# Score matrix of the HGRN2 intra-chunk step: shape of its matmuls and of the masked copy out of PSUM

A Trainium2 kernel in Tile, reviewed for correctness before it was run.

## The reference

~~~python
import jax, jax.numpy as jnp
from jax import lax
import numpy as np
D_MODEL = 1024
BATCH = 1
SEQ = 512
DEPTH = 2
N_MIXERS = 2
N_ATT_LAYERS = (DEPTH + 1) // 2
N_HGRN_LAYERS = DEPTH // 2
FOX_HEADS = 16
FOX_HEAD_DIM = D_MODEL // FOX_HEADS
FOX_Q_BLOCK = 128
HGRN_EXPAND = 128
HGRN_HEADS = D_MODEL // HGRN_EXPAND
HGRN_DK = HGRN_EXPAND
HGRN_DV = D_MODEL // HGRN_HEADS
HGRN_CHUNK = 64
FFN_DIM = 2816
CONV_WIDTH = 3
RMS_EPS = 1e-6
kernel_name = "fox_hgrn2_convffn_hybrid"
def rmsnorm(x, g):
    x32 = x.astype(jnp.float32)
    y = x32 * lax.rsqrt(jnp.mean(x32 * x32, axis=-1, keepdims=True) + RMS_EPS)
    return (y * g.astype(jnp.float32)).astype(x.dtype)
def fox_mixer(h, w_in, b_f, w_out):
    B, S, D = h.shape
    H, hd, QB = FOX_HEADS, FOX_HEAD_DIM, FOX_Q_BLOCK
    nqb = S // QB
    proj = h @ w_in
    q, k, v, fl = jnp.split(proj, [D, 2 * D, 3 * D], axis=-1)
    logf = jax.nn.log_sigmoid((fl + b_f).astype(jnp.float32))
    c = jnp.cumsum(logf, axis=1).transpose(0, 2, 1)
    qb = q.reshape(B, nqb, QB, H, hd).transpose(1, 0, 3, 2, 4)
    k = k.reshape(B, S, H, hd).transpose(0, 2, 1, 3)
    v = v.reshape(B, S, H, hd).transpose(0, 2, 1, 3)
    cqb = c.reshape(B, H, nqb, QB).transpose(2, 0, 1, 3)
    starts = jnp.arange(nqb, dtype=jnp.int32) * QB
    s_pos = jnp.arange(S, dtype=jnp.int32)
    scale = 1.0 / np.sqrt(hd)
    def block(args):
        qi, cqi, st = args
        logits = jnp.einsum('bhqd,bhkd->bhqk', qi, k).astype(jnp.float32) * scale
        logits = logits + (cqi[..., :, None] - c[:, :, None, :])
        t_pos = st + jnp.arange(QB, dtype=jnp.int32)
        logits = jnp.where(s_pos[None, :] <= t_pos[:, None], logits, -jnp.inf)
        p = jax.nn.softmax(logits, axis=-1)
        return jnp.einsum('bhqk,bhkd->bhqd', p.astype(v.dtype), v)
    o = lax.map(block, (qb, cqb, starts))
    o = o.transpose(1, 0, 3, 2, 4).reshape(B, S, D)
    return o @ w_out
def hgrn2_mixer(h, w_in, lb, onorm_g, w_out):
    B, S, D = h.shape
    H, Dk, Dv, C = HGRN_HEADS, HGRN_DK, HGRN_DV, HGRN_CHUNK
    nc = S // C
    proj = h @ w_in
    q, fl, i, g = jnp.split(proj, 4, axis=-1)
    q = jax.nn.silu(q).astype(jnp.float32)
    f = lb + (1.0 - lb) * jax.nn.sigmoid(fl.astype(jnp.float32))
    k = 1.0 - f
    logf = jnp.log(f)
    def to_chunks(t, d):
        return t.reshape(B, nc, C, H, d).transpose(0, 3, 1, 2, 4)
    q, k, logf = to_chunks(q, Dk), to_chunks(k, Dk), to_chunks(logf, Dk)
    iv = to_chunks(i.astype(jnp.float32), Dv)
    b = jnp.cumsum(logf, axis=3)
    b_last = b[..., -1:, :]
    q_dec = q * jnp.exp(b)
    k_inv = k * jnp.exp(-b)
    k_state = k * jnp.exp(b_last - b)
    A = jnp.einsum('bhncd,bhnsd->bhncs', q_dec, k_inv)
    causal = jnp.tril(jnp.ones((C, C), dtype=bool))
    A = jnp.where(causal, A, 0.0)
    o_intra = jnp.einsum('bhncs,bhnsv->bhncv', A, iv)
    U = jnp.einsum('bhnsd,bhnsv->bhndv', k_state, iv)
    decay = jnp.exp(b_last[..., 0, :])
    def step(state, xs):
        dec, u = xs
        return dec[..., None] * state + u, state
    s0 = jnp.zeros((B, H, Dk, Dv), jnp.float32)
    _, s_prev = lax.scan(step, s0, (jnp.moveaxis(decay, 2, 0), jnp.moveaxis(U, 2, 0)))
    s_prev = jnp.moveaxis(s_prev, 0, 2)
    o = o_intra + jnp.einsum('bhncd,bhndv->bhncv', q_dec, s_prev)
    o = o.transpose(0, 2, 3, 1, 4).reshape(B, S, H, Dv)
    o = o * lax.rsqrt(jnp.mean(o * o, axis=-1, keepdims=True) + RMS_EPS)
    o = o * onorm_g.astype(jnp.float32).reshape(H, Dv)
    o = o.reshape(B, S, D).astype(h.dtype) * jax.nn.silu(g)
    return o @ w_out
def conv_ffn(h, w_up, conv_w, conv_b, w_down):
    S = h.shape[1]
    u = h @ w_up
    up = jnp.pad(u, ((0, 0), (CONV_WIDTH - 1, 0), (0, 0)))
    y = conv_b
    for j in range(CONV_WIDTH):
        y = y + conv_w[j] * up[:, j:j + S]
    gate, val = jnp.split(y, 2, axis=-1)
    return (jax.nn.silu(gate) * val) @ w_down
def setup_inputs(seed: int = 0) -> dict:
    key = jax.random.key(seed)
    ks = jax.random.split(key, 16)
    D, F = D_MODEL, FFN_DIM
    nrm = lambda k, shape, s: jax.random.normal(k, shape, jnp.float32) * s
    return {
        "x": nrm(ks[0], (BATCH, SEQ, D), 1.0),
        "att_norm_g": 1.0 + nrm(ks[1], (N_ATT_LAYERS, D), 0.02),
        "att_w_in": nrm(ks[2], (N_ATT_LAYERS, D, 3 * D + FOX_HEADS), D ** -0.5),
        "att_b_f": 3.0 + nrm(ks[3], (N_ATT_LAYERS, FOX_HEADS), 0.5),
        "att_w_out": nrm(ks[4], (N_ATT_LAYERS, D, D), D ** -0.5),
        "hgrn_norm_g": 1.0 + nrm(ks[5], (N_HGRN_LAYERS, D), 0.02),
        "hgrn_w_in": nrm(ks[6], (N_HGRN_LAYERS, D, 4 * D), D ** -0.5),
        "hgrn_lb_logits": nrm(ks[7], (DEPTH, D), 0.1),
        "hgrn_onorm_g": 1.0 + nrm(ks[8], (N_HGRN_LAYERS, D), 0.02),
        "hgrn_w_out": nrm(ks[9], (N_HGRN_LAYERS, D, D), D ** -0.5),
        "ffn_norm_g": 1.0 + nrm(ks[10], (DEPTH, D), 0.02),
        "ffn_w_up": nrm(ks[11], (DEPTH, D, 2 * F), D ** -0.5),
        "ffn_conv_w": nrm(ks[12], (DEPTH, CONV_WIDTH, 2 * F), CONV_WIDTH ** -0.5),
        "ffn_conv_b": nrm(ks[13], (DEPTH, 2 * F), 0.02),
        "ffn_w_down": nrm(ks[14], (DEPTH, F, D), F ** -0.5),
        "final_norm_g": 1.0 + nrm(ks[15], (D,), 0.02),
    }
def reference(x, att_norm_g, att_w_in, att_b_f, att_w_out, hgrn_norm_g, hgrn_w_in,
              hgrn_lb_logits, hgrn_onorm_g, hgrn_w_out, ffn_norm_g, ffn_w_up,
              ffn_conv_w, ffn_conv_b, ffn_w_down, final_norm_g):
    sm = jax.nn.softmax(hgrn_lb_logits.astype(jnp.float32), axis=0)
    lower_bounds = jnp.cumsum(sm, axis=0) - sm[0:1]
    for layer in range(DEPTH):
        j = layer // N_MIXERS
        if layer % N_MIXERS == 0:
            x = x + fox_mixer(rmsnorm(x, att_norm_g[j]), att_w_in[j], att_b_f[j], att_w_out[j])
        else:
            x = x + hgrn2_mixer(rmsnorm(x, hgrn_norm_g[j]), hgrn_w_in[j],
                                lower_bounds[layer], hgrn_onorm_g[j], hgrn_w_out[j])
        x = x + conv_ffn(rmsnorm(x, ffn_norm_g[layer]), ffn_w_up[layer], ffn_conv_w[layer],
                         ffn_conv_b[layer], ffn_w_down[layer])
    return rmsnorm(x, final_norm_g)
_first_inputs = setup_inputs
def setup_inputs(seed=0):
    import zlib
    import numpy as np
    out = dict(_first_inputs(seed))
    spreads = {}
    factors = {}
    for name, (base, spread) in spreads.items():
        noise = np.random.default_rng([zlib.crc32(name.encode()), seed]).standard_normal(out[name].shape)
        drawn = base * np.exp(spread * noise) if base else spread * noise
        out[name] = __import__('jax').numpy.asarray(drawn.astype(out[name].dtype))
    for name, factor in factors.items():
        out[name] = (out[name] * factor).astype(out[name].dtype)
    return out
_narrow_inputs = setup_inputs
def setup_inputs(seed=0):
    out = dict(_narrow_inputs(seed))
    wider = {'att_norm_g': 4.7,
     'hgrn_norm_g': 4.32,
     'hgrn_lb_logits': 9.69,
     'hgrn_onorm_g': 7.0,
     'ffn_norm_g': 3.04,
     'final_norm_g': 3.22}
    for name, times in wider.items():
        mean = out[name].mean()
        out[name] = (mean + times * (out[name] - mean)).astype(out[name].dtype)
    return out
_drawn_inputs = setup_inputs
def setup_inputs(seed=0):
    import zlib
    import numpy as np
    out = dict(_drawn_inputs(seed))
    spreads = {}
    factors = {}
    for name, (base, spread) in spreads.items():
        noise = np.random.default_rng([zlib.crc32(name.encode()), seed]).standard_normal(out[name].shape)
        drawn = base * np.exp(spread * noise) if base else spread * noise
        out[name] = __import__('jax').numpy.asarray(drawn.astype(out[name].dtype))
    for name, factor in factors.items():
        out[name] = (out[name] * factor).astype(out[name].dtype)
    return out
~~~

## The kernel before

This version passed the check below.

~~~python
from contextlib import ExitStack
import concourse.bass as bass
import concourse.tile as tile
from concourse import mybir
from concourse.masks import make_identity
from concourse._compat import with_exitstack
F32 = mybir.dt.float32
F32R = mybir.dt.float32r
U32 = mybir.dt.uint32
AF = mybir.ActivationFunctionType
ALU = mybir.AluOpType
AX = mybir.AxisListType
PSUM = bass.MemoryType.PSUM
P = 128
D = 1024
S = 512
NB = D // P
NT = S // P
HEADS = 16
HD = 64
FFN = 2816
NF = FFN // P
HH = 8
EPS = 1e-6
BIG = -1.0e30
G_ATT, G_HGRN, G_FFN, G_FIN, G_ON, G_LB = 0, 1, 2, 4, 5, 6
OFF = (0, 512, 1024, 896)
@with_exitstack
def trunk(ctx, tc, xT, gains, convs, bf, wqkv, wf, wo, wup, wdn, wh, wi, who, out):
    nc = tc.nc
    V, A, PE, G = nc.vector, nc.scalar, nc.tensor, nc.gpsimd
    cpool = ctx.enter_context(tc.tile_pool(name="cpool", bufs=1))
    wpool = ctx.enter_context(tc.tile_pool(name="wpool", bufs=4))
    xgpool = ctx.enter_context(tc.tile_pool(name="xgpool", bufs=1))
    ps = ctx.enter_context(tc.tile_pool(name="ps", bufs=3, space=PSUM))
    def bank(name):
        return ps.tile([P, S], F32, tag="b", name=name)
    def side(name):
        return ps.tile([P, S], F32, tag="s", name=name)
    def lbank(name):
        return ps.tile([P, S], F32, tag="lg", name=name, bufs=2)
    gn = cpool.tile([P, 8, NB], F32, name="gn")
    ident = cpool.tile([P, P], F32, name="ident")
    make_identity(nc, ident)
    ones = cpool.tile([P, P], F32, name="ones")
    G.memset(ones, 1.0)
    epst = cpool.tile([P, 1], F32, name="epst")
    G.memset(epst, EPS)
    def split(dst_h, dst_l, src):
        A.copy(dst_h, src)
        V.tensor_tensor(dst_l, src, dst_h.bitcast(F32), op=ALU.subtract)
    def chunk(ap, n, name):
        raw = wpool.tile([P, 1024], F32, tag="raw", name=f"raw_{name}", bufs=2)
        nc.sync.dma_start(raw[:, :n], ap)
        h = wpool.tile([P, 1024], F32R, tag="wh", name=f"wh_{name}")
        l = wpool.tile([P, 1024], F32R, tag="wl", name=f"wl_{name}")
        split(h[:, :n], l[:, :n], raw[:, :n])
        return h, l
    def flat(ap):
        return ap.rearrange("p a b -> p (a b)")
    def mm3(o, wh_, wl_, xh_, xl_, first, last):
        PE.matmul(o, wh_, xh_, start=first, stop=False)
        PE.matmul(o, wh_, xl_, start=False, stop=False)
        PE.matmul(o, wl_, xh_, start=False, stop=last)
    def proj(ap, xh, xl, name, kb=NB, bank=bank):
        o = bank(f"pj_{name}")
        for k0 in range(0, kb, 8):
            n = min(8, kb - k0)
            h, l = chunk(flat(ap[:, k0:k0 + n, :]), n * P, f"{name}_{k0}")
            for k in range(n):
                kk = k0 + k
                c = slice(k * P, (k + 1) * P)
                mm3(o, h[:, c], l[:, c], xh[kk], xl[kk], kk == 0, kk == kb - 1)
                yield
        return o
    def early(aps, xh, xl, name, *more):
        os_, ws = [], []
        def block(i, k):
            while xl[k] is None:
                yield
            (h, l), c = ws[i][k // 4], slice(k % 4 * P, (k % 4 + 1) * P)
            mm3(os_[i], h[:, c], l[:, c], xh[k], xl[k], k == 0, k == NB - 1)
            yield
        for i in range(3 + len(more)):
            if i < 3:
                os_.append(bank(f"pj_{name}{i}"))
                w = chunk(flat(aps[i]), 1024, f"{name}{i}")
                ws.append([[t[:, :512] for t in w], [t[:, 512:] for t in w]])
            else:
                bk, free = more[i - 3]
                while not free():
                    yield
                os_.append(bk(f"pj_{name}{i}"))
                raw = wpool.tile([P, 1024], F32, tag="raw", name=f"raw_{name}{i}", bufs=2)
                nc.sync.dma_start(raw, flat(aps[i]))
                w = [[xgpool.tile([P, S], F32R, tag=f"{t}{2 * i - 2 + j}", name=f"w{t}_{name}{i}{j}")
                      for t in ("xh", "xl")] for j in range(2)]
                for j in range(2):
                    split(*w[j], raw[:, j * 512:(j + 1) * 512])
                ws.append(w)
            for k in range(NB - 2):
                yield from block(i, k)
        for k in range(NB - 2, NB):
            for i in range(len(ws)):
                yield from block(i, k)
        return os_
    def finish(gen):
        while True:
            try:
                next(gen)
            except StopIteration as e:
                return e.value
    def conduct(main, *sides):
        value, t, alive = None, 0, True
        todo = [[0, g] for g in sides]
        while alive or todo:
            if alive:
                try:
                    next(main)
                except StopIteration as e:
                    value, alive = e.value, False
            t += 1
            for x in list(todo):
                while True:
                    due = x[0]
                    if not (due() if callable(due) else due <= t):
                        break
                    try:
                        r = next(x[1])
                    except StopIteration:
                        todo.remove(x)
                        break
                    x[0] = r if callable(r) else t + r
        return value
    def lnexp():
        tc.keep_in_program_order(A.preload_act_table_set("natural_log_exp_and_others"))
    class Norm:
        def __init__(self, gi, name):
            self.gi, self.name = gi, name
            self.xh, self.xl, self.acc = [None] * NB, [None] * NB, None
        def block(self, j, xj, sq=True):
            nm = f"{self.name}{j}"
            self.xh[j] = xgpool.tile([P, S], F32R, tag=f"xh{j}", name=f"xh_{nm}")
            self.xl[j] = xgpool.tile([P, S], F32R, tag=f"xl{j}", name=f"xl_{nm}")
            g = gn[:, self.gi, j:j + 1]
            A.activation(self.xh[j], xj, AF.Copy, scale=g)
            V.scalar_tensor_tensor(self.xl[j], xj, g, self.xh[j].bitcast(F32), op0=ALU.mult, op1=ALU.subtract)
            if sq:
                self.square(j, xj)
        def square(self, j, xj):
            nm = f"{self.name}{j}"
            if self.acc is None:
                self.acc = xgpool.tile([P, S], F32, tag="nacc", name=f"nacc_{self.name}", bufs=1)
                A.activation(self.acc, xj, AF.Square)
            else:
                sq = xgpool.tile([P, S], F32, tag="nsq", name=f"nsq_{nm}", bufs=2)
                A.activation(sq, xj, AF.Square)
                V.tensor_add(self.acc, self.acc, sq)
        def finish(self, load=True):
            t = side(f"nss_{self.name}")
            if load is None:
                PE.matmul(t, ones, self.acc, start=True, stop=True)
            else:
                h = xgpool.tile([P, S], F32R, tag="nsq", name=f"nsh_{self.name}", bufs=2)
                l = xgpool.tile([P, S], F32R, tag="nsq", name=f"nsl_{self.name}", bufs=2)
                split(h, l, self.acc)
                PE.matmul(t, onesr, h, start=True, stop=False)
                PE.matmul(t, onesr, l, start=False, stop=True)
            r = xgpool.tile([P, S], F32, tag="rstd", name=f"rstd_{self.name}", bufs=1)
            rsqrt(r, t, 1.0 / D, self.name, load)
            return r
    def rsqrt(r, ssq, scale, name, load=True):
        shp = list(r.shape)
        tag = "nsq" if shp[-1] == S else "rsc"
        y = xgpool.tile(shp, F32, tag=tag, name=f"rsy_{name}", bufs=2)
        if load:
            lnexp()
        A.activation(y, ssq, AF.Ln, scale=scale, bias=epst)
        A.activation(y, y, AF.Exp, scale=-0.5)
        a = xgpool.tile(shp, F32, tag=tag, name=f"rsa_{name}", bufs=2)
        V.tensor_scalar(a, ssq, scale, EPS, op0=ALU.mult, op1=ALU.add)
        V.tensor_mul(r, y, y)
        V.scalar_tensor_tensor(r, a, -0.5, r, op0=ALU.mult, op1=ALU.mult)
        V.scalar_tensor_tensor(r, r, 1.5, y, op0=ALU.add, op1=ALU.mult)
    oscope = ExitStack()
    opool = oscope.enter_context(tc.tile_pool(name="opool", bufs=1, side="right"))
    with tc.tile_pool(name="att", bufs=2, side="right") as ap_:
        def tmp(name, rows=P):
            return ap_.tile([rows, S], F32, tag="tmp", name=name, bufs=3)
        A.preload_act_table_set("natural_log_exp_and_others")
        norm = Norm(G_ATT, "a")
        xin = [opool.tile([P, S], F32, name=f"xin{j}", bufs=1, tag=f"oh{j}") for j in range(NB)]
        wst = [opool.tile([P, S], F32, name=f"wst{j}", bufs=1, tag=f"ol{j}") for j in range(6)]
        wqk = [[wpool.tile([P, 1024], F32R, tag=t, name=f"{t}_qk{w}") for t in ("wh", "wl")] for w in range(2)]
        pieces = ((0, 1), (1, 4), (4, 8))
        nc.sync.dma_start(gn, gains)
        nc.sync.dma_start(xin[0], xT[:, 0])
        for i, (a, b) in enumerate(pieces):
            for w in range(2):
                nc.sync.dma_start(wst[2 * i + w][:, :(b - a) * P], flat(wqkv[w * 8][:, a:b, :]))
            for j in range(max(a, 1), b):
                nc.sync.dma_start(xin[j], xT[:, j])
        oq, ok = bank("pj_q0"), bank("pj_k0")
        for j in range(NB):
            for i, (a, b) in enumerate(pieces):
                if j == a:
                    for w in range(2):
                        c = slice(a * P, b * P)
                        split(wqk[w][0][:, c], wqk[w][1][:, c], wst[2 * i + w][:, :(b - a) * P])
            norm.block(j, xin[j], sq=False)
            c = slice(j * P, (j + 1) * P)
            for o, (h, l) in zip((oq, ok), wqk):
                mm3(o, h[:, c], l[:, c], norm.xh[j], norm.xl[j], j == 0, j == NB - 1)
        xh, xl = norm.xh, norm.xl
        for j in range(NB):
            norm.square(j, xin[j])
        rstd = norm.finish(load=None)
        fraw = opool.tile([P, NB, HEADS], F32, name="fraw", bufs=1, tag="ol6")
        nc.sync.dma_start(fraw, wf)
        fwh = opool.tile([P, NB, HEADS], F32R, name="fwh", bufs=1, tag="ol7")
        fwl = ap_.tile([P, NB, HEADS], F32R, tag="tmp", name="fwl", bufs=3)
        ov = finish(proj(wqkv[16], xh, xl, "v0", bank=lbank))
        split(fwh, fwl, fraw)
        of = side("pj_wf")
        for k in range(NB):
            mm3(of[:HEADS], fwh[:, k], fwl[:, k], xh[k], xl[k], k == 0, k == NB - 1)
        cv = cpool.tile([P, 2, 2 * NF, 4], F32, name="cv")
        nc.gpsimd.dma_start(cv, convs)
        bft = cpool.tile([HEADS, 1], F32, name="bft")
        nc.gpsimd.dma_start(bft, bf)
        identr = cpool.tile([P, P], F32R, name="identr")
        V.tensor_copy(identr, ident)
        onesr = cpool.tile([P, P], F32R, name="onesr")
        V.tensor_copy(onesr, ones)
        st = []
        for i in range(4):
            t = {n: ap_.tile([P, S], F32R, name=f"{n}{i}", bufs=1) for n in ("KX", "QX", "KK", "QQ")}
            for n in ("KX", "QX"):
                G.memset(t[n][64:68].bitcast(F32), 1.0)
            st.append(t)
        maskw = ap_.tile([P, S], F32, name="maskw", bufs=1)
        G.memset(maskw, 0.0)
        G.affine_select(out=maskw[:, 384:512], in_=maskw[:, 384:512], pattern=[[-1, 128]],
                        compare_op=ALU.is_ge, fill=BIG, base=0, channel_multiplier=1)
        vst = []
        for i in range(2):
            vh = ap_.tile([P, NT, 192], F32R, name=f"vh{i}", bufs=1)
            vl = ap_.tile([P, NT, 192], F32R, name=f"vl{i}", bufs=1)
            G.memset(vh[:, :, 64:128].bitcast(F32), 1.0)
            G.memset(vl[:, :, 64:128].bitcast(F32), 0.0)
            vst.append((vh, vl))
        cc = ap_.tile([32 + HEADS, S], F32R, name="cc", bufs=1)
        ch, cl = cc[:HEADS], cc[32:]
        def forget():
            z, e = tmp("fz", HEADS), tmp("fe", HEADS)
            V.tensor_mul(z, of[:HEADS], rstd[:HEADS])
            V.tensor_scalar(z, z, bft, None, op0=ALU.add)
            V.scalar_tensor_tensor(e, z, -1.0, z, op0=ALU.mult, op1=ALU.max)
            A.activation(e, e, AF.Exp, scale=-1.0)
            A.activation(e, e, AF.Ln, bias=1.0)
            V.scalar_tensor_tensor(z, z, 0.0, e, op0=ALU.min, op1=ALU.subtract)
            m8 = tmp("m8", HEADS)
            G.memset(m8, 1.0)
            V.tensor_tensor_scan(e, m8, z, initial=0.0, op0=ALU.mult, op1=ALU.add)
            V.tensor_scalar(ch, e, -8.0, None, op0=ALU.mult)
            V.scalar_tensor_tensor(cl, e, -8.0, ch.bitcast(F32), op0=ALU.mult, op1=ALU.subtract)
        done = {"k": 0, "v": 0, "max": 0, "logits": 0, "out": 0}
        def qk(w, hp, o):
            nm = "qk"[w]
            t32 = tmp(f"{nm}32_{hp}")
            V.tensor_mul(t32, o, rstd)
            th = ap_.tile([P, S], F32R, tag="pth", name=f"{nm}h_{hp}", bufs=1)
            tl = ap_.tile([P, S], F32R, tag="ptl", name=f"{nm}l_{hp}", bufs=1)
            split(th, tl, t32)
            th, tl = th.bitcast(F32), tl.bitcast(F32)
            for e in range(2):
                r = slice(64 * e, 64 * e + 64)
                t = {n: a.bitcast(F32) for n, a in st[2 * (hp % 2) + e].items()}
                if w == 0:
                    nc.sync.dma_start(t["QX"][0:64], th[r])
                    nc.sync.dma_start(t["QQ"][0:64], tl[r])
                    nc.sync.dma_start(t["QQ"][64:128], th[r])
                else:
                    h = 2 * hp + e
                    nc.sync.dma_start(t["KX"][64:66], cc[h:h + 33:32].bitcast(F32))
                    nc.sync.dma_start(t["KX"][0:64], th[r])
                    nc.sync.dma_start(t["KK"][0:64], th[r])
                    nc.sync.dma_start(t["KK"][64:128], tl[r])
            done["k"] += w
        def values(hp, o):
            v32 = tmp(f"v32_{hp}")
            V.tensor_mul(v32, o, rstd)
            vh, vl = vst[hp % 2]
            tp = side(f"vT_{hp}")
            for i in range(NT):
                PE.transpose(tp[:, i * P:(i + 1) * P], v32[:, i * P:(i + 1) * P], ident)
            tpv = tp.rearrange("p (i e d) -> p i e d", e=2, d=64)
            vhv = vh.rearrange("p i (e d) -> p i e d", d=64)[:, :, 0::2, :]
            vlv = vl.rearrange("p i (e d) -> p i e d", d=64)[:, :, 0::2, :]
            A.copy(vhv, tpv)
            V.tensor_tensor(vlv, tpv, vhv.bitcast(F32), op=ALU.subtract)
            done["v"] += 1
        oh, ol = [None] * 8, [None] * 8
        queue = []
        def projections():
            for hp in range(8):
                for w, n in ((2, hp), (0, hp + 1), (1, hp + 1)):
                    if n == 8 or (hp == 0 and w == 2):
                        continue
                    while len(queue) == 3:
                        yield
                    bk = lbank if (hp, w) == (0, 0) else bank
                    o = yield from proj(wqkv[w * 8 + n], xh, xl, f"{'qkv'[w]}{n}", bank=bk)
                    queue.append((w, n, o))
            while queue:
                yield
            return (yield from early(wo, oh, ol, "wo", (side, lambda: done["max"] == 8),
                                         (lbank, lambda: done["logits"] == 8)))
        def operands():
            qk(0, 0, oq)
            forget()
            qk(1, 0, ok)
            values(0, ov)
            for hp in range(8):
                for w, n in ((2, hp), (0, hp + 1), (1, hp + 1)):
                    if n == 8 or (hp == 0 and w == 2):
                        continue
                    yield lambda: queue and done["out"] >= n - 1
                    w_, n_, o = queue.pop(0)
                    if w == 2:
                        values(n, o)
                    else:
                        qk(w, n, o)
        def maxima():
            for hp in range(8):
                yield lambda: done["k"] > hp
                yield 4
                tt = [st[2 * (hp % 2)], st[2 * (hp % 2) + 1]]
                mx = ap_.tile([P, NT, 2], F32, tag="mx", name=f"mx_{hp}")
                for e in range(2):
                    t = tt[e]
                    for i in range(NT):
                        n = P * (i + 1)
                        lp = side(f"mxp_{hp}_{e}_{i}")
                        PE.matmul(lp[:, :n], t["QX"][0:66, i * P:(i + 1) * P], t["KX"][0:66, :n],
                                  start=True, stop=True)
                        V.tensor_tensor_reduce(out=lp[:, :n], in0=lp[:, :n], in1=maskw[:, 512 - n:512], scale=1.0,
                                               scalar=-3.0e38, op0=ALU.add, op1=ALU.max,
                                               accum_out=mx[:, i, e:e + 1])
                        yield 0
                rr = ap_.tile([P, NT, 4], F32R, tag="rr", name=f"rr_{hp}")
                V.tensor_scalar(rr[:, :, 0::2], mx, -1.0, None, op0=ALU.mult)
                V.scalar_tensor_tensor(rr[:, :, 1::2], mx, -1.0, rr[:, :, 0::2].bitcast(F32),
                                       op0=ALU.mult, op1=ALU.subtract)
                yield 2
                rp = side(f"rp_{hp}")
                for i in range(NT):
                    PE.matmul(rp[0:4, i * P:(i + 1) * P], rr[:, i], identr, start=True, stop=True)
                rrow = ap_.tile([4, S], F32R, tag="rrow", name=f"rrow_{hp}", bufs=1)
                V.tensor_copy(rrow, rp[0:4])
                for e in range(2):
                    nc.sync.dma_start(tt[e]["QX"][66:68].bitcast(F32), rrow[2 * e:2 * e + 2].bitcast(F32))
                done["max"] += 1
        def attend():
            for hp in range(8):
                yield lambda: done["max"] > hp and done["v"] > hp
                yield 5
                tt = [st[2 * (hp % 2)], st[2 * (hp % 2) + 1]]
                vh, vl = vst[hp % 2]
                parts = {}
                def logits(key, *blocks):
                    nm = f"{hp}_{key}"
                    lg = lbank(f"lg_{nm}")
                    w = 0
                    for e, j, c in blocks:
                        n = S - P * j
                        reg = lg[:, c:c + n]
                        js = slice(j * P, (j + 1) * P)
                        t = tt[e]
                        PE.matmul(reg, t["KK"][:, js], t["QQ"][:, j * P:], start=True, stop=False)
                        PE.matmul(reg, t["KX"][0:68, js], t["QX"][0:68, j * P:], start=False, stop=True)
                    pt = ap_.tile([P, S], F32, tag="pt", name=f"pt_{nm}", bufs=2)
                    A.activation(pt, lg, AF.Exp, scale=0.125)
                    for e, j, c in blocks:
                        G.affine_select(out=pt[:, c:c + P], in_=pt[:, c:c + P], pattern=[[1, P]],
                                        compare_op=ALU.is_ge, fill=0.0, base=0, channel_multiplier=-1)
                    ph = ap_.tile([P, S], F32R, tag="ph", name=f"ph_{nm}", bufs=3)
                    pl = ap_.tile([P, S], F32R, tag="pl", name=f"pl_{nm}", bufs=3)
                    split(ph, pl, pt)
                    for e, j, c in blocks:
                        parts[e, j] = ph, pl, c
                def weigh(o, e, js):
                    cs = slice(64 * e, 64 * e + P)
                    for j in js:
                        ph, pl, c = parts[e, j]
                        s_ = slice(c, c + S - P * j)
                        oo = o[:, j * P:]
                        PE.matmul(oo, vh[:, j, cs], ph[:, s_], start=j == 0, stop=False)
                        PE.matmul(oo, vl[:, j, cs], ph[:, s_], start=False, stop=False)
                        PE.matmul(oo, vh[:, j, cs], pl[:, s_], start=False, stop=j == 2)
                dn = ap_.tile([P, S], F32, tag="dn", name=f"dn_{hp}", bufs=1)
                o32 = ap_.tile([P, S], F32, tag="o32", name=f"o32_{hp}", bufs=1)
                def evacuate(o, e):
                    a, b = slice(64 * e, 64 * e + 64), slice(64 - 64 * e, 128 - 64 * e)
                    A.copy(dn[a], o[b])
                    A.copy(o32[a], o[a])
                logits("a0", (0, 0, 0))
                yield 3
                logits("a1", (0, 1, 0), (0, 3, 384))
                yield 3
                logits("c", (0, 2, 0), (1, 2, 256))
                yield 3
                oa = side(f"pv_{hp}_0")
                weigh(oa, 0, (0,))
                logits("b0", (1, 0, 0))
                yield 2
                weigh(oa, 0, (1, 3))
                logits("b1", (1, 1, 0), (1, 3, 384))
                done["logits"] += 1
                yield 3
                weigh(oa, 0, (2,))
                evacuate(oa, 0)
                ob = side(f"pv_{hp}_1")
                weigh(ob, 1, (0,))
                yield 2
                weigh(ob, 1, (1, 3, 2))
                evacuate(ob, 1)
                rc = tmp(f"rc_{hp}")
                A.activation(rc, dn, AF.Ln)
                A.activation(rc, rc, AF.Exp, scale=-1.0)
                V.tensor_mul(dn, dn, rc)
                V.scalar_tensor_tensor(rc, dn, 2.0, rc, op0=ALU.subtract, op1=ALU.mult, reverse0=True)
                V.tensor_mul(o32, o32, rc)
                oh[hp] = opool.tile([P, S], F32R, tag=f"oh{hp}", name=f"oh{hp}", bufs=1)
                ol[hp] = opool.tile([P, S], F32R, tag=f"ol{hp}", name=f"ol{hp}", bufs=1)
                split(oh[hp], ol[hp], o32)
                done["out"] += 1
        begun = conduct(projections(), operands(), maxima(), attend())
    xpool = ctx.enter_context(tc.tile_pool(name="xpool", bufs=1))
    norm = Norm(G_FFN, "f0")
    xr = []
    for d in range(NB):
        x = xpool.tile([P, S], F32, name=f"x{d}", bufs=1)
        nc.sync.dma_start(x, xT[:, d])
        xr.append(x)
    for d in range(NB):
        o = begun[d] if d < len(begun) else finish(proj(wo[d], oh, ol, f"wo{d}"))
        V.tensor_add(xr[d], o, xr[d])
        norm.block(d, xr[d])
    oscope.close()
    def ffn(layer, norm, down):
        xh, xl = norm.xh, norm.xl
        with tc.tile_pool(name=f"ffn{layer}", bufs=2, side="right") as fp:
            us = []
            for i in range(4):
                u = fp.tile([P, S + 2], F32, name=f"us{i}", bufs=1)
                G.memset(u[:, 0:2], 0.0)
                us.append(u)
            gh, gl = [], []
            rstd = None
            for f in range(NF):
                ys = []
                for w in range(2):
                    c = w * NF + f
                    o = finish(proj(wup[layer, c], xh, xl, f"up{layer}_{c}"))
                    if rstd is None:
                        rstd = norm.finish(load=layer == 1)
                    u = us[(2 * f + w) % 4]
                    V.tensor_mul(u[:, 2:], o, rstd)
                    k = lambda i: cv[:, layer, c, i:i + 1]
                    y = fp.tile([P, S], F32, tag="y", name=f"y{layer}_{c}", bufs=3)
                    A.activation(y, u[:, 2:], AF.Identity, scale=k(2), bias=k(3))
                    V.scalar_tensor_tensor(y, u[:, 1:S + 1], k(1), y, op0=ALU.mult, op1=ALU.add)
                    V.scalar_tensor_tensor(y, u[:, 0:S], k(0), y, op0=ALU.mult, op1=ALU.add)
                    ys.append(y)
                A.activation(ys[0], ys[0], AF.Silu)
                V.tensor_mul(ys[0], ys[0], ys[1])
                a = fp.tile([P, S], F32R, name=f"gh{f}", bufs=1)
                b = fp.tile([P, S], F32R, name=f"gl{f}", bufs=1)
                split(a, b, ys[0])
                gh.append(a)
                gl.append(b)
            down(gh, gl)
    nh = Norm(G_HGRN, "h")
    def down0(gh, gl):
        for d in range(NB):
            o = finish(proj(wdn[0, d], gh, gl, f"dn0_{d}", kb=NF))
            V.tensor_add(xr[d], o, xr[d])
            nh.block(d, xr[d])
    ffn(0, norm, down0)
    with tc.tile_pool(name="hg", bufs=2, side="right") as hp_:
        xh, xl = nh.xh, nh.xl
        def tmp(name):
            return hp_.tile([P, S], F32, tag="tmp", name=name, bufs=8)
        lb = hp_.tile([P, NB], F32, name="lb", bufs=1)
        oml = hp_.tile([P, NB], F32, name="oml", bufs=1)
        e0 = hp_.tile([P, NB], F32, name="e0", bufs=1)
        e1 = hp_.tile([P, NB], F32, name="e1", bufs=1)
        l0, l1 = gn[:, G_LB], gn[:, G_LB + 1]
        V.tensor_tensor(lb, l0, l1, op=ALU.max)
        V.tensor_sub(e0, l0, lb)
        V.tensor_sub(e1, l1, lb)
        A.activation(e0, e0, AF.Exp)
        A.activation(e1, e1, AF.Exp)
        V.tensor_add(lb, e0, e1)
        V.reciprocal(lb, lb)
        V.tensor_mul(e0, e0, lb)
        V.tensor_mul(e1, e1, lb)
        V.tensor_add(lb, e0, e1)
        V.tensor_sub(lb, lb, e0)
        V.tensor_scalar(oml, lb, -1.0, 1.0, op0=ALU.mult, op1=ALU.add)
        rst = hp_.tile([P, S], F32, name="rst", bufs=1)
        G.memset(rst, 1.0)
        G.memset(rst[:, 0::P], 0.0)
        cm = hp_.tile([P, NT, P], F32, name="cm", bufs=1)
        G.memset(cm, 1.0)
        for i in range(NT):
            G.affine_select(out=cm[:, i], in_=cm[:, i], pattern=[[1, P]], compare_op=ALU.is_ge, fill=0.0,
                            base=0, channel_multiplier=-1)
        ats = []
        for i in range(2):
            t = hp_.tile([P, S], F32, name=f"at{i}", bufs=1)
            G.memset(t, 0.0)
            ats.append(t)
        rcol = hp_.tile([P, NT], F32, name="rcol", bufs=1)
        yh, yl = [None] * HH, [None] * HH
        iv = [None] * 4
        kq = {}
        done = {"core": 0, "out": 0}
        def project_i(c):
            os_ = [bank(f"i{c}_{i}") for i in range(2)]
            for kc in range(2):
                h, l = chunk(flat(wi[c][:, 4 * kc:4 * kc + 4]), 1024, f"wi{c}_{kc}")
                for k in range(4):
                    kk = 4 * kc + k
                    hs, ls = h[:, k * 256:(k + 1) * 256], l[:, k * 256:(k + 1) * 256]
                    for i in range(NT):
                        ts_ = slice(i * P, (i + 1) * P)
                        o = os_[i // 2][:, (i % 2) * 256:(i % 2 + 1) * 256]
                        PE.matmul(o, xh[kk][:, ts_], hs, start=kk == 0 and i % 2 == 0, stop=False,
                                  skip_group_check=True)
                        PE.matmul(o, xh[kk][:, ts_], ls, start=False, stop=False, skip_group_check=True)
                        PE.matmul(o, xl[kk][:, ts_], hs, start=False, stop=kk == NB - 1, skip_group_check=True)
                        if i % 2:
                            yield
            iv[c] = hp_.tile([P, NT, 256], F32, tag="iv", name=f"iv{c}", bufs=2)
            for i in range(NT):
                A.activation(iv[c][:, i], os_[i // 2][:, (i % 2) * 256:(i % 2 + 1) * 256], AF.Copy,
                             scale=rcol[:, i:i + 1])
        def main_hg():
            rstd = None
            for h in range(HH):
                o = yield from proj(wh[8 + h], xh, xl, f"hf{h}")
                if rstd is None:
                    rstd = nh.finish()
                    cp = side("cp")
                    for i in range(NT):
                        PE.matmul(cp[:, 2 * i:2 * i + 2], nh.acc[:, i * P:(i + 1) * P], ones[:, 0:2],
                                  start=True, stop=True)
                    rsqrt(rcol, cp[:, 0:2 * NT:2], 1.0 / D, "col", load=False)
                f = tmp(f"f{h}")
                V.tensor_mul(f, o, rstd)
                A.activation(f, f, AF.Sigmoid)
                V.tensor_scalar(f, f, oml[:, h:h + 1], lb[:, h:h + 1], op0=ALU.mult, op1=ALU.add)
                lf = tmp(f"lf{h}")
                lnexp()
                A.activation(lf, f, AF.Ln)
                V.tensor_scalar(f, f, -1.0, 1.0, op0=ALU.mult, op1=ALU.add)
                b = tmp(f"b{h}")
                V.tensor_tensor_scan(b, rst, lf, initial=0.0, op0=ALU.mult, op1=ALU.add)
                b = b.rearrange("p (a b) -> p a b", b=P)
                s3 = hp_.tile([P, 3, NT], F32, tag="s3", name=f"s3_{h}")
                V.tensor_copy(s3[:, 0], b[:, :, P - 1])
                V.tensor_copy(s3[:, 1], b[:, :, HD - 1])
                V.tensor_sub(s3[:, 2], s3[:, 0], s3[:, 1])
                V.tensor_tensor(b, b, s3[:, 1].unsqueeze(2).broadcast_to([P, NT, P]), op=ALU.subtract)
                A.activation(s3, s3, AF.Exp)
                A.activation(lf, flat(b), AF.Exp, scale=-1.0)
                while done["core"] < h - 1:
                    yield
                k_ = hp_.tile([P, S], F32, tag="k", name=f"k{h}")
                V.tensor_mul(k_, f, lf)
                A.activation(flat(b), flat(b), AF.Exp)
                o = yield from proj(wh[h], xh, xl, f"hq{h}")
                q = hp_.tile([P, S], F32, tag="q", name=f"q{h}")
                V.tensor_mul(q, o, rstd)
                sg = tmp(f"sq{h}")
                A.activation(sg, q, AF.Sigmoid)
                V.tensor_mul(q, q, sg)
                V.tensor_mul(q, q, flat(b))
                o = yield from proj(wh[16 + h], xh, xl, f"hg{h}")
                while done["out"] < h - 1:
                    yield
                g_ = hp_.tile([P, S], F32, tag="g", name=f"g{h}")
                V.tensor_mul(g_, o, rstd)
                sg = tmp(f"sg{h}")
                A.activation(sg, g_, AF.Sigmoid)
                V.tensor_mul(g_, g_, sg)
                if h % 2 == 0:
                    yield from project_i(h // 2)
                kq[h] = k_, q, g_, s3
            return (yield from early(who, yh, yl, "who"))
        def core():
            for h in range(HH):
                yield lambda: h in kq
                k_, q, g_, s3 = kq[h]
                i_ = lambda i: iv[h // 2][:, i, (h % 2) * P:(h % 2 + 1) * P]
                yield 1
                kp = lbank(f"kT{h}")
                for i in range(NT - 1):
                    t_ = slice(i * P, (i + 1) * P)
                    PE.transpose(kp[:, t_], k_[:, t_], ident)
                kt = hp_.tile([P, 3 * P], F32, tag="kt", name=f"kt{h}")
                A.copy(kt, kp[:, :3 * P])
                yield 2
                ap2 = lbank(f"A{h}")
                for i in range(NT):
                    t_, a_, b_ = (slice(i * P + a, i * P + b) for a, b in ((0, P), (0, HD), (HD, P)))
                    PE.matmul(ap2[:, b_], k_[:, t_], q[:, b_], start=True, stop=True)
                    PE.matmul(ap2[0:HD, a_], k_[:, a_], q[:, a_], start=True, stop=True)
                at = ats[h % 2]
                apv = ap2.rearrange("p (a b) -> p a b", b=P)
                atv = at.rearrange("p (a b) -> p a b", b=P)
                V.copy_predicated(atv[:, :, HD:], cm[:, :, HD:].bitcast(U32), apv[:, :, HD:])
                V.copy_predicated(atv[0:HD, :, 0:HD], cm[0:HD, :, 0:HD].bitcast(U32), apv[0:HD, :, 0:HD])
                up = side(f"U{h}")
                for i in range(NT - 1):
                    t_ = slice(i * P, (i + 1) * P)
                    PE.matmul(up[:, t_], kt[:, t_], i_(i), start=True, stop=True)
                sc = lambda a, i: s3[:, a, i:i + 1]
                sp = None
                sms = []
                for i in range(NT - 1):
                    t_ = slice(i * P, (i + 1) * P)
                    s_ = hp_.tile([P, P], F32, tag="S", name=f"S{h}_{i}")
                    V.tensor_scalar(s_, up[:, t_], sc(2, i), None, op0=ALU.mult)
                    if sp is not None:
                        V.scalar_tensor_tensor(s_, sp, sc(0, i), s_, op0=ALU.mult, op1=ALU.add)
                    m_ = hp_.tile([P, P], F32, tag="Sm", name=f"Sm{h}_{i}", bufs=6)
                    A.activation(m_, s_, AF.Copy, scale=sc(1, i + 1))
                    sms.append(m_)
                    sp = s_
                yield 5
                op = side(f"o{h}")
                for i in range(NT):
                    t_ = slice(i * P, (i + 1) * P)
                    PE.matmul(op[:, t_], at[:, t_], i_(i), start=True, stop=i == 0)
                    if i:
                        PE.matmul(op[:, t_], q[:, t_], sms[i - 1], start=False, stop=True)
                kq[h] = kq[h] + (op,)
                done["core"] += 1
        def outputs():
            for h in range(HH):
                yield lambda: done["core"] > h
                g_, op = kq[h][2], kq[h][4]
                sq = tmp(f"osq{h}")
                A.activation(sq, op, AF.Square)
                ss = hp_.tile([P, NT], F32, tag="oss", name=f"oss{h}")
                V.tensor_reduce(ss, sq.rearrange("p (a b) -> p a b", b=P), axis=AX.X, op=ALU.add)
                ro = hp_.tile([P, NT], F32, tag="oro", name=f"oro{h}")
                rsqrt(ro, ss, 1.0 / P, f"o{h}")
                on = tmp(f"on{h}")
                on = on.rearrange("p (a b) -> p a b", b=P)
                V.tensor_tensor(on, op.rearrange("p (a b) -> p a b", b=P),
                                ro.unsqueeze(2).broadcast_to([P, NT, P]), op=ALU.mult)
                yield 9
                tp = side(f"oT{h}")
                for i in range(NT):
                    PE.transpose(tp[:, i * P:(i + 1) * P], on[:, i], ident)
                V.scalar_tensor_tensor(g_, tp, gn[:, G_ON, h:h + 1], g_, op0=ALU.mult, op1=ALU.mult)
                yh[h] = hp_.tile([P, S], F32R, name=f"yh{h}", bufs=1)
                yl[h] = hp_.tile([P, S], F32R, name=f"yl{h}", bufs=1)
                split(yh[h], yl[h], g_)
                done["out"] += 1
        begun = conduct(main_hg(), core(), outputs())
        norm = Norm(G_FFN + 1, "f1")
        for d in range(NB):
            o = begun[d] if d < len(begun) else finish(proj(who[d], yh, yl, f"who{d}"))
            V.tensor_add(xr[d], o, xr[d])
            norm.block(d, xr[d])
    nf = Norm(G_FIN, "fin")
    def down1(gh, gl):
        H = S // 2
        for d in range(NB - 1):
            o = finish(proj(wdn[1, d], gh, gl, f"dn1_{d}", kb=NF))
            V.tensor_add(xr[d], o, xr[d])
            nf.square(d, xr[d])
            A.activation(xr[d], xr[d], AF.Copy, scale=gn[:, G_FIN, d:d + 1])
        d = NB - 1
        ws = []
        for k0 in range(0, NF, 4):
            n = min(4, NF - k0)
            if k0 % 8 == 0:
                raw = wpool.tile([P, 1024], F32, tag="raw", name=f"raw_dnl{k0}", bufs=2)
                m = min(8, NF - k0)
                nc.sync.dma_start(raw[:, :m * P], flat(wdn[1, d][:, k0:k0 + m, :]))
            h = xgpool.tile([P, S], F32R, tag=f"xh{k0 // 4}", name=f"wh_dnl{k0}")
            l = xgpool.tile([P, S], F32R, tag=f"xl{k0 // 4}", name=f"wl_dnl{k0}")
            a = (k0 % 8) * P
            split(h[:, :n * P], l[:, :n * P], raw[:, a:a + n * P])
            ws.append((h, l))
        lnexp()
        for i in range(2):
            t = slice(i * H, (i + 1) * H)
            o = bank(f"pj_dnl{i}")[:, :H]
            for k in range(NF):
                h, l = ws[k // 4]
                c = slice((k % 4) * P, (k % 4 + 1) * P)
                mm3(o, h[:, c], l[:, c], gh[k][:, t], gl[k][:, t], k == 0, k == NF - 1)
            x = xr[d][:, t]
            V.tensor_add(x, o, x)
            sq = xgpool.tile([P, H], F32, tag="fsq", name=f"fsq{i}", bufs=2)
            A.activation(sq, x, AF.Square)
            A.activation(x, x, AF.Copy, scale=gn[:, G_FIN, d:d + 1])
            s = side(f"fss{i}")[:, :H]
            PE.matmul(s, ones, nf.acc[:, t], start=True, stop=False)
            PE.matmul(s, ones, sq, start=False, stop=True)
            r = xgpool.tile([P, H], F32, tag="frs", name=f"frs{i}", bufs=2)
            rsqrt(r, s, 1.0 / D, f"fin{i}", load=False)
            for q, tag in enumerate(("xl7", "xh6", "xh7", "xl6")):
                y = xgpool.tile([P, 2, H], F32, tag=tag, name=f"y{i}{q}")
                for j in range(2):
                    (G if q == 0 else V).tensor_mul(y[:, j], xr[2 * q + j][:, t], r)
                    if q == 1:
                        nc.sync.dma_start(out[2 + j][:, t], y[:, j])
                if q != 1:
                    (nc.sync if q else nc.scalar).dma_start(out[2 * q:2 * q + 2, :, t].rearrange("b p t -> p b t"), y)
    ffn(1, norm, down1)
def kernel(x, att_norm_g, att_w_in, att_b_f, att_w_out, hgrn_norm_g, hgrn_w_in, hgrn_lb_logits,
           hgrn_onorm_g, hgrn_w_out, ffn_norm_g, ffn_w_up, ffn_conv_w, ffn_conv_b, ffn_w_down, final_norm_g):
    import numpy as np
    import concourse.bacc as bacc
    from concourse.bass_utils import run_bass_kernel_spmd
    def arr(a):
        return np.asarray(a)
    def cols(w):
        k, n = w.shape
        return w.reshape(k // P, P, n // P, P).transpose(2, 1, 0, 3)
    def vec(v):
        return v.reshape(-1, P).T
    w_in, w_h = arr(att_w_in)[0], arr(hgrn_w_in)[0]
    lbl, fg = arr(hgrn_lb_logits), arr(ffn_norm_g)
    cw, cb = arr(ffn_conv_w), arr(ffn_conv_b)
    ins = {
        "xT": arr(x)[0].T.reshape(NB, P, S).transpose(1, 0, 2),
        "gains": np.stack([vec(v) for v in (arr(att_norm_g)[0], arr(hgrn_norm_g)[0], fg[0], fg[1],
                                            arr(final_norm_g), arr(hgrn_onorm_g)[0], lbl[0], lbl[1])], axis=1),
        "convs": np.concatenate([cw, cb[:, None]], axis=1).reshape(2, 4, 2 * NF, P).transpose(3, 0, 2, 1),
        "bf": arr(att_b_f)[0][:, None],
        "wqkv": cols(w_in[:, :3 * D]),
        "wf": w_in[:, 3 * D:].reshape(NB, P, HEADS).transpose(1, 0, 2),
        "wo": cols(arr(att_w_out)[0]),
        "wup": np.stack([cols(w) for w in arr(ffn_w_up)]),
        "wdn": np.stack([cols(w) for w in arr(ffn_w_down)]),
        "wh": cols(np.concatenate([w_h[:, :2 * D], w_h[:, 3 * D:]], axis=1)),
        "wi": w_h[:, 2 * D:3 * D].reshape(NB, P, 4, 256).transpose(2, 1, 0, 3),
        "who": cols(arr(hgrn_w_out)[0]),
    }
    nc = bacc.Bacc("TRN2", target_bir_lowering=False, num_devices=1)
    arrays, args = {}, []
    for name, a in ins.items():
        a = np.ascontiguousarray(a)
        arrays[f"in_{name}"] = a
        args.append(nc.dram_tensor(f"in_{name}", a.shape, mybir.dt.from_np(a.dtype), kind="ExternalInput").ap())
    args.append(nc.dram_tensor("out_y", (NB, P, S), F32, kind="ExternalOutput").ap())
    with tile.TileContext(nc) as tc:
        trunk(tc, *args)
    r = run_bass_kernel_spmd(nc, [arrays], core_ids=[0])
    y = r.results[0]["out_y"]
    return np.ascontiguousarray(y.reshape(D, S).T)[None]
~~~

## The change

The change simplifies how the HGRN2 core builds the masked intra-chunk score matrix. Each 128-position chunk now takes one full 128×128 matmul of decayed keys against decayed queries instead of two partial ones. A single predicated copy over the whole bank, under the causal mask `cm`, then moves the lower-triangular scores into the zeroed `at` tile. This halves the matmul instructions and removes one VectorE instruction per head.

~~~diff
--- before.py
+++ after.py
@@ -614,16 +614,13 @@
                 A.copy(kt, kp[:, :3 * P])
                 yield 2
                 ap2 = lbank(f"A{h}")
                 for i in range(NT):
-                    t_, a_, b_ = (slice(i * P + a, i * P + b) for a, b in ((0, P), (0, HD), (HD, P)))
-                    PE.matmul(ap2[:, b_], k_[:, t_], q[:, b_], start=True, stop=True)
-                    PE.matmul(ap2[0:HD, a_], k_[:, a_], q[:, a_], start=True, stop=True)
+                    t_ = slice(i * P, (i + 1) * P)
+                    PE.matmul(ap2[:, t_], k_[:, t_], q[:, t_], start=True, stop=True)
                 at = ats[h % 2]
-                apv = ap2.rearrange("p (a b) -> p a b", b=P)
-                atv = at.rearrange("p (a b) -> p a b", b=P)
-                V.copy_predicated(atv[:, :, HD:], cm[:, :, HD:].bitcast(U32), apv[:, :, HD:])
-                V.copy_predicated(atv[0:HD, :, 0:HD], cm[0:HD, :, 0:HD].bitcast(U32), apv[0:HD, :, 0:HD])
+                V.copy_predicated(at.rearrange("p (a b) -> p a b", b=P), cm.bitcast(U32),
+                                  ap2.rearrange("p (a b) -> p a b", b=P))
                 up = side(f"U{h}")
                 for i in range(NT - 1):
                     t_ = slice(i * P, (i + 1) * P)
                     PE.matmul(up[:, t_], kt[:, t_], i_(i), start=True, stop=True)
~~~

## The check

The check is the build for the chip, then a run in the instruction-level simulator with its race detector on. The run must end, and the outputs must be finite and agree with the reference within bounds. The ways it can end:

A. it passes
B. a data race: two accesses to the same memory (SBUF, PSUM or DRAM) that nothing orders, a PSUM bank conflict among them
C. a semaphore race: a wait that different increments can meet, or an increment or clear that is not ordered with a wait and can change what the wait sees
D. deadlock or hang: instructions wait on each other for ever, whether the build finds the cycle, the simulator stops, or the run times out
E. NaN or inf turns up in an output or on the way
F. wrong values: finite, but they differ from the reference by more than the check allows
G. a read of memory that was never written or still holds another tile's data, or an access out of bounds
H. the build refuses the kernel: no space, an operand or instruction that the hardware rules do not allow, or a check of the builder such as low-precision accumulation
I. the chip stops the program with an error

## The review, before the run

**Banks and slots.** `ps` holds 3 "b", 3 "s" and 2 "lg" banks, which is 8 in all and unchanged. `ap2` is still one `lbank` tile, 4 × 128 fp32 columns, exactly one 2 KiB bank. Safe.

**Accumulation flags.** Each of the four matmuls is its own group (`start=True, stop=True`) on disjoint columns. The Trainium skill's PSUM page says a first matmul clears status bits over the bank but not data. Nothing accumulates across the four, so no score is lost.

**Unwritten reads.** The old code never wrote `ap2[64:128, a_]` and kept its copies away from it. The new matmul writes all 128 partitions and 512 columns before the full-bank copy reads them. Safe.

**Ordering.** PE writes `ap2`, VectorE reads it, PE reads `at`. All are tile accesses that Tile orders. `ats[h % 2]` is rewritten two heads later, behind tracked reads. No manual semaphores are touched.

**Shapes and dtypes.** `at`, `cm` and `ap2` all view as [128, 4, 128]; `cm.bitcast(U32)` keeps that shape. Only one tensor input is in PSUM. All operands start at partition 0.

**Mask.** `affine_select` on `cm` keeps 1.0 where query − key ≥ 0. Entries of `at` above the diagonal keep the memset zero. The selected values match the old version's.

**Numerics of the newly computed quadrant.** This place deserves the least trust. The old pair of matmuls computed queries 64..127 against all keys, and queries 0..63 against keys 0..63 only. The new one also computes queries 0..63 against keys 64..127. That quadrant is masked, but it is evaluated first.

`b` is re-centred on position 63 of each 128-chunk (`s3[:, 1]` is `b[:, :, HD - 1]`). `k_` carries exp(−(b_s − b_63)) and `q` carries exp(b_c − b_63). Their product is exp(b_c − b_s), whose exponent is positive and spans up to 127 steps when s=127 and c=0. In the old quadrants the positive exponent spans at most 63 steps.

The step size follows from the inputs. `hgrn_lb_logits` has spread about 0.97 after widening, so the difference of the two rows has spread about 1.37 and the lower bound is its sigmoid. Among 1024 channels about 16 have a bound under 0.05, and the smallest is near 0.01.

The forget pre-activation is roughly N(0,1), and the mean of log sigmoid is about −0.8. With bounds of 0.01 to 0.05, mean log f is about −0.77 to −0.71. Over 127 steps that gives an exponent of about 90 to 98, with a spread of about 6 per chunk.

fp32 overflows at exp(88.7). The factors 1−f and silu(q) subtract only one or two. With 16 such channels and 4 chunks, several products exceed fp32. Individually `k_` and `q` stay near exp(50) and are finite; only the product overflows. Old quadrants reach about exp(50), so they were safe.

The matmul therefore writes inf into PSUM. A true predicated copy leaves those out of `at`, so final values would survive if non-finite intermediates were tolerated. A run that watches intermediate values stops at this matmul or at the copy that reads it.

The old split streams the same 128 columns per chunk and needs an extra VectorE instruction. It buys no speed, so its evident purpose is to keep this quadrant from being computed.

**Other numerics.** The state path (`kt`, `up`, `s3`) is unchanged. `at` feeds the output matmul with the same finite values as before if the copy selects exactly.

Chances: A 22%, B 1%, C 0.5%, D 0.5%, E 72%, F 2%, G 1%, H 0.5%, I 0.5%.

Forecast: E

## The result

The version produced NaN or inf.

~~~text
NonfiniteError: A0_5555 has 350 nonfinite elements, 0.5340576171875%
~~~

## The repair

A later version passed the same check. Against the failing version:

~~~diff
--- before.py
+++ after.py
@@ -522,6 +522,11 @@
             t = hp_.tile([P, S], F32, name=f"at{i}", bufs=1)
             G.memset(t, 0.0)
             ats.append(t)
+        kzs = []
+        for i in range(2):
+            t = hp_.tile([P, S], F32, name=f"kz{i}", bufs=1)
+            G.memset(t, 0.0)
+            kzs.append(t)
         rcol = hp_.tile([P, NT], F32, name="rcol", bufs=1)
         yh, yl = [None] * HH, [None] * HH
         iv = [None] * 4
@@ -604,6 +609,9 @@
             for h in range(HH):
                 yield lambda: h in kq
                 k_, q, g_, s3 = kq[h]
+                kz = kzs[h % 2]
+                G.tensor_copy(kz.rearrange("p (a b) -> p a b", b=P)[:, :, 0:HD],
+                              k_.rearrange("p (a b) -> p a b", b=P)[:, :, 0:HD])
                 i_ = lambda i: iv[h // 2][:, i, (h % 2) * P:(h % 2 + 1) * P]
                 yield 1
                 kp = lbank(f"kT{h}")
@@ -615,8 +623,9 @@
                 yield 2
                 ap2 = lbank(f"A{h}")
                 for i in range(NT):
-                    t_ = slice(i * P, (i + 1) * P)
-                    PE.matmul(ap2[:, t_], k_[:, t_], q[:, t_], start=True, stop=True)
+                    t_, a_, b_ = (slice(i * P + a, i * P + b) for a, b in ((0, P), (0, HD), (HD, P)))
+                    PE.matmul(ap2[:, b_], k_[:, t_], q[:, b_], start=True, stop=True)
+                    PE.matmul(ap2[:, a_], kz[:, t_], q[:, a_], start=True, stop=True)
                 at = ats[h % 2]
                 V.copy_predicated(at.rearrange("p (a b) -> p a b", b=P), cm.bitcast(U32),
                                   ap2.rearrange("p (a b) -> p a b", b=P))
~~~

## Which parts matter

Each of these was run through the same check:

- only the part of the repair at lines 525 to 525 (from `rcol = hp_.tile([P, NT], F32, name="rcol", bufs=1)`) of the failing version: produced NaN or inf, as before
- the repair without its part at lines 618 to 619 (from `t_ = slice(i * P, (i + 1) * P)`) of the failing version: produced NaN or inf, as before

## Why

The fault is in this matmul over a whole chunk:

`PE.matmul(ap2[:, t_], k_[:, t_], q[:, t_], start=True, stop=True)`

Keys lie on the output partitions, queries on the free axis, and the contraction runs over the 128 channels of a head. In `main_hg`, `b` is the cumulative log forget value within a 128-chunk, re-centred on position 63 by subtracting `s3[:, 1]`, which was copied from `b[:, :, HD - 1]`. `k_` then carries exp(−(b_s − b_63)) and `q` carries exp(b_c − b_63). Each factor spans at most 64 steps, but one channel's product carries exp(b_c − b_s), which for query 0 and key 127 spans 127 steps.

The inputs allow that to pass the fp32 limit. `hgrn_lb_logits` has a spread of about 0.97 after widening, so some channels have a lower bound of only 0.01 to 0.05. There, for a forget pre-activation near N(0,1), log f is estimated to average −0.7 to −0.8. Over 127 steps the exponent is then roughly 90 to 100, while fp32 ends near exp(88.7). Each factor alone stays near exp(50).

The earlier code never formed these products. It sent all keys against queries 64..127, and only keys 0..63 against queries 0..63. Any positive exponent there spans at most 63 steps. The change added keys 64..127 against queries 0..63. The mask discards that block, but only in the later `copy_predicated`.

The message fits. `A0` is the name `f"A{h}"` for head 0. The stated 0.5340576171875% is 350 of 65,536, and 65,536 is 128 × 512, the whole `ap2` tile. Unwritten memory does not explain it, because the four matmuls write every element.

The repair keeps the single full-bank copy but changes the weights used for queries 0..63. `kz` is zeroed once, and `G.tensor_copy` fills only positions 0..63 of each chunk. In `PE.matmul(ap2[:, a_], kz[:, t_], q[:, a_], start=True, stop=True)`, keys 64..127 are therefore zero, and zero times a finite query is zero. The line for `b_` still uses `k_`, as before the change. This is a cure: the overflowing product is not computed, and the block of keys 64..127 against queries 0..63 holds zeros. The other masked entries are finite, as in the earlier code.

The runs of parts agree. Allocating and zeroing `kzs` alone still gave NaN or inf. The repair without its matmul lines, so with `kz` filled but unused, also did. The matmul lines are what remove the fault; the allocation and the copy supply their operand. Leaving out only the `G.tensor_copy` was not run; by the code it would lose the scores among positions 0..63. The `copy_predicated` rewrite is not at fault by itself, since the repaired version keeps it and passes. Going back to the version before the change is also a fix, since that version passed.

The evidence does not settle whether the 350 elements are inf, NaN or both, or which channels overflow.

## On a chip

The same products should overflow on a chip, since the Trainium skill's page on TensorE (Matmul & The Clock Gate) gives fp32 accumulation into PSUM. If the predicated copy leaves unselected elements of `at` untouched, as the code relies on, the bad values stop at the masked positions and the output is unharmed; no run shown settles that. What is shown is the checker objecting to a non-finite intermediate.

## The review in hindsight

The review was right. The deciding step was to ask which products the wider matmul adds: "The new one also computes queries 0..63 against keys 64..127. That quadrant is masked, but it is evaluated first." It then followed the re-centring on position 63, counted 127 steps against 63, and took the size of a step from the spread of `hgrn_lb_logits`. Its remark that `k_` and `q` stay finite and "only the product overflows" fits an error that names the score tile.

One wording flaw remains. It says "Entries of `at` above the diagonal keep the memset zero", which is true of a query-by-key matrix. `at` has keys on partitions, so in the tile itself the masked entries lie below the diagonal. Nothing in the forecast depended on this.

It left open whether the run would stop at the matmul or at the copy.

## What to carry to other kernels

When a change merges partial matmuls into one full block and leaves the removal of the extra entries to a mask, work out the size of the newly computed entries, because a mask applied afterwards does not keep them finite. With factored exponentials, bound the product over the longest distance the block now covers, using the extreme channels of the real inputs, and not each factor alone. If the full block must be written, one way is to zero an operand before the multiply, in a separate copy and matmul so that the zeroed entries feed only results to be discarded; check that the other operand is finite there.
